# A change to a kernel

A Trainium2 kernel in raw Bass. Each change is traced through the code before it is run; then its result is given, and at the end why.

## The inputs

From the reference program:

~~~python
D_MODEL = 1024
BATCH = 1
SEQ = 512
DEPTH = 2
DEC_BATCH = 8
DEC_SEQ = 4
PAST_LEN = 256
PAGE_SIZE = 128
N_MIXERS = 2
N_ATTN_LAYERS = (DEPTH + 1) // 2
N_SSD_LAYERS = DEPTH // 2
DILATED_GROUPS = ((128, 1), (512, 4), (2048, 16))
ATTN_Q_HEADS = 16
ATTN_KV_HEADS = 4
HEAD_DIM = 128
ATTN_WIDTH = ATTN_Q_HEADS * HEAD_DIM
ATTN_KV_WIDTH = ATTN_KV_HEADS * HEAD_DIM
ATTN_SPLITS = [ATTN_WIDTH] * 3 + [ATTN_KV_WIDTH] * 3 + [ATTN_KV_WIDTH] * 3 + [ATTN_WIDTH]
ATTN_IN_DIM = sum(ATTN_SPLITS)
ROPE_THETA = 10000.0
SSD_D_INNER = 2 * D_MODEL
SSD_HEAD_DIM = 64
SSD_HEADS = SSD_D_INNER // SSD_HEAD_DIM
SSD_GROUPS = 4
SSD_HEADS_PER_GROUP = SSD_HEADS // SSD_GROUPS
SSD_STATE = 128
SSD_CONV = 4
SSD_CHUNK = 128
SSD_CONV_DIM = SSD_D_INNER + 2 * SSD_GROUPS * SSD_STATE
SSD_SPLITS = [SSD_D_INNER, SSD_CONV_DIM, SSD_HEADS]
SSD_IN_DIM = sum(SSD_SPLITS)
NORM_EPS = 1e-6
kernel_name = "hybrid_dilated_swa_mamba2_decoder_step"
_drawn_inputs = setup_inputs
def setup_inputs(seed: int = 0) -> dict:
    key = jax.random.key(seed)
    ks = jax.random.split(key, 20)
    f32 = jnp.float32
    def nrm(k, shape, scale):
        return scale * jax.random.normal(k, shape, f32)
    def kv_shape(win, batch, past):
        return (N_ATTN_LAYERS, batch, min(win, past), 2, ATTN_KV_HEADS, HEAD_DIM)
    dt0 = jnp.exp(jax.random.uniform(ks[15], (N_SSD_LAYERS, SSD_HEADS), f32,
                                     math.log(1e-3), math.log(1e-1)))
    return {
        "x_prompt": nrm(ks[0], (BATCH, SEQ, D_MODEL), 1.0),
        "x_sample": nrm(ks[1], (DEC_BATCH, DEC_SEQ, D_MODEL), 1.0),
        "cache_kv_w128": nrm(ks[2], kv_shape(DILATED_GROUPS[0][0], DEC_BATCH, PAST_LEN), 1.0),
        "cache_kv_w512": nrm(ks[3], kv_shape(DILATED_GROUPS[1][0], DEC_BATCH, PAST_LEN), 1.0),
        "cache_kv_w2048": nrm(ks[4], kv_shape(DILATED_GROUPS[2][0], DEC_BATCH, PAST_LEN), 1.0),
        "state_ssm": nrm(ks[5], (N_SSD_LAYERS, DEC_BATCH, SSD_HEADS, SSD_HEAD_DIM, SSD_STATE), 0.1),
        "state_conv": nrm(ks[6], (N_SSD_LAYERS, DEC_BATCH, SSD_CONV - 1, SSD_CONV_DIM), 1.0),
        "norm_pre": 1.0 + nrm(ks[7], (DEPTH, D_MODEL), 0.05),
        "norm_post": 1.0 + nrm(ks[8], (DEPTH, D_MODEL), 0.05),
        "attn_w_in": nrm(ks[9], (N_ATTN_LAYERS, D_MODEL, ATTN_IN_DIM), D_MODEL ** -0.5),
        "attn_w_out": nrm(ks[10], (N_ATTN_LAYERS, ATTN_WIDTH, D_MODEL), ATTN_WIDTH ** -0.5),
        "ssd_w_in": nrm(ks[11], (N_SSD_LAYERS, D_MODEL, SSD_IN_DIM), D_MODEL ** -0.5),
        "ssd_conv_w": nrm(ks[12], (N_SSD_LAYERS, SSD_CONV, SSD_CONV_DIM), SSD_CONV ** -0.5),
        "ssd_conv_b": nrm(ks[13], (N_SSD_LAYERS, SSD_CONV_DIM), 0.02),
        "ssd_dt_bias": dt0 + jnp.log(-jnp.expm1(-dt0)),
        "ssd_a_log": jnp.log(jax.random.uniform(ks[14], (N_SSD_LAYERS, SSD_HEADS), f32, 1.0, 16.0)),
        "ssd_d": 1.0 + nrm(ks[16], (N_SSD_LAYERS, SSD_HEADS), 0.1),
        "ssd_norm_w": 1.0 + nrm(ks[17], (N_SSD_LAYERS, SSD_D_INNER), 0.05),
        "ssd_w_out": nrm(ks[18], (N_SSD_LAYERS, SSD_D_INNER, D_MODEL), SSD_D_INNER ** -0.5),
    }
def setup_inputs(seed=0):
    import zlib
    import numpy as np
    out = dict(_drawn_inputs(seed))
    spreads = {}
    factors = {}
    for name, (base, spread) in spreads.items():
        noise = np.random.default_rng([zlib.crc32(name.encode()), seed]).standard_normal(out[name].shape)
        drawn = base * np.exp(spread * noise) if base else spread * noise
        out[name] = __import__('jax').numpy.asarray(drawn.astype(out[name].dtype))
    for name, factor in factors.items():
        out[name] = (out[name] * factor).astype(out[name].dtype)
    return out
~~~

## The kernel

This version passes the check below. Parts that the changes do not touch are left out, as marked.

~~~python
from contextlib import ExitStack
import numpy as np
import concourse.bass as bass
from concourse import mybir
F32 = mybir.dt.float32
F32R = mybir.dt.float32r
ALU = mybir.AluOpType
ACT = mybir.ActivationFunctionType
AX = mybir.AxisListType.X
P = 128
D = 1024
KD = D // P
SEQ = 512
NB, NT = 8, 4
# ... lines 15 to 22 left out
NH = 4
PAIR = 2
WINDOWS = ((128, 1), (512, 4), (2048, 16))
NW = len(WINDOWS)
# ... lines 27 to 33 left out
    def sb(self, name, shape, dt=F32):
        return self.ctx.enter_context(self.nc.sbuf_tensor(f"{self.tag}_{name}", shape, dt))
    def ps(self, name, shape, dt=F32):
        return self.ctx.enter_context(self.nc.psum_tensor(f"{self.tag}_{name}", shape, dt))
    def sem(self, name):
        return self.nc.alloc_semaphore(name=f"{self.tag}_{name}")
class Plan:
    def __init__(self, ahead, behind, tiles, banks, unbanked):
        self.ahead, self.behind, self.tiles, self.banks, self.unbanked = ahead, behind, tiles, banks, unbanked
# ... lines 43 to 52 left out
        self.plan, self.head, self.tail, self.base = plan, head, tail, base
# ... lines 54 to 82 left out
def norm_phase(nc, tag, xt, ident, ident_dram, uhi, ulo, pre, src, ring, w_dram, w_at):
    w, whi, wlo = ring
    with ExitStack() as ctx:
# ... lines 86 to 89 left out
        square = m.sb("square", [P, 2, D])
# ... lines 91 to 151 left out
        def _(dve):
            for step in range(TT + 2):
                if step < TT:
# ... lines 155 to 159 left out
                    dve.reciprocal(stats[0:n, i, 1:2], stats[0:n, i, 1:2]).then_inc(inv_ready, 1)
# ... lines 161 to 169 left out
                if step >= 2:
                    i, r = step - 2, ROWS[step - 2]
                    dve.wait_ge(hi_ready, i + 1)
                    dve.tensor_tensor(ulo[:, :, span[i]].rearrange("p (a k) c -> p a k c", a=2),
                                      turned[:, i % 2, :, 0:4 * r].rearrange("p a (k c) -> p a k c", k=4),
                                      uhi[:, :, span[i]].bitcast(F32).rearrange("p (a k) c -> p a k c", a=2),
                                      ALU.subtract).then_inc(lo_ready, 1)
def mix_phase(nc, tag, ring, w_out, part, y_held, y_dram, xt, x_src, ident, post, dst, uhi, ulo, pre=None, nxt=None):
    w, whi, wlo = ring
    with ExitStack() as ctx:
# ... lines 180 to 185 left out
        sums = m.sb("sums", [P, TT, KD])
        stats = m.sb("stats", [P, 6, TT])
        normed = m.sb("normed", [P, 2, D])
        square = m.sb("square", [P, D])
# ... lines 190 to 197 left out
        acc_ready, fm_ready, back_ready, rows_ready = (m.sem(n) for n in ("acc_ready", "fm_ready", "back_ready", "rows_ready"))
# ... lines 199 to 210 left out
        more = PAIR if nxt is not None else 0
# ... lines 212 to 235 left out
        def _(pe):
# ... lines 237 to 250 left out
            def turn(o):
                r = o % PAIR
                pe.wait_ge(fm_ready, o + 1)
                if o >= PAIR:
                    pe.wait_ge(rows_ready, o - 1)
                for i in range(TT):
                    last = pe.transpose(back[0:ROWS[i], r, i // (TT - 1), (i % (TT - 1)) * P:(i % (TT - 1) + 1) * P],
                                        fm[:, r, span[i]], ident[:, :])
                last.then_inc(back_ready, 1)
# ... lines 260 to 279 left out
        def _(act):
# ... lines 281 to 284 left out
            def square_rows(o):
                act.wait_ge(rows_ready, o + 1)
# ... lines 287 to 323 left out
        def _(dve):
            def add_part(o):
# ... lines 326 to 328 left out
                dve.tensor_tensor(two(fm[:, o % PAIR]), halves(acc[:, o % PAIR]), two(part[o]), ALU.add).then_inc(fm_ready, 1)
            def get_rows(o):
# ... lines 331 to 333 left out
                dve.tensor_copy(rows[0:NS, TT - 1, at], back[0:NS, r, 1, 0:P]).then_inc(rows_ready, 1)
# ... lines 335 to 338 left out
            dve.sem_inc(wlo_ready, PAIR)
            for n, k in enumerate(order):
                dve.wait_ge(yhi_ready, n + 1)
                dve.tensor_tensor(ulo[:, k, :], y[k], uhi[:, k, :].bitcast(F32), ALU.subtract).then_inc(ylo_ready, 1)
# ... lines 343 to 355 left out
            dve.tensor_copy(last_rows[0:NS, TT - 1, :], back[0:NS, 1, 1, 0:P]).then_inc(rows_ready, 1)
# ... lines 357 to 361 left out
            steps = 0
            def then(ins):
                nonlocal steps
                steps += 1
                ins.then_inc(stat_step, 1)
                dve.wait_ge(stat_step, steps)
# ... lines 368 to 370 left out
            dve.reciprocal(stats[:, 1, :], stats[:, 1, :]).then_inc(inv_ready, 1)
# ... lines 372 to 375 left out
            for step in range(TT + 3 if pre is not None else TT):
                if step < TT:
                    i, n = step, ROWS[step]
                    dve.scalar_tensor_tensor(out=xt[0:n, i, :], in0=rows[0:n, i, :], scalar=stats[0:n, 2, i:i + 1],
                                             in1=xt[0:n, i, :], op0=ALU.mult, op1=ALU.add).then_inc(h_ready, 1)
                if pre is None:
                    continue
                if 1 <= step <= TT:
# ... lines 384 to 386 left out
                    dve.reciprocal(stats[0:n, 4, i:i + 1], stats[0:n, 4, i:i + 1]).then_inc(inv_ready, 1)
# ... lines 388 to 396 left out
                if step >= 3:
                    i, r = step - 3, ROWS[step - 3]
                    dve.wait_ge(hi_ready, i + 1)
                    dve.tensor_tensor(ulo[:, :, span[i]].rearrange("p (a k) c -> p a k c", a=2),
                                      acc[:, i % 2, :, 0:4 * r].rearrange("p a (k c) -> p a k c", k=4),
                                      uhi[:, :, span[i]].bitcast(F32).rearrange("p (a k) c -> p a k c", a=2),
                                      ALU.subtract).then_inc(lo_ready, 1)
        @block.gpsimd
        def _(pool):
# ... lines 406 to 413 left out
            for o in range(KD, KD + more):
                pool.wait_ge(whi_ready, o - PAIR + 1)
                pool.tensor_tensor(wlo[:, o % PAIR], w[:, o % PAIR], whi[:, o % PAIR].bitcast(F32), ALU.subtract) \
                    .then_inc(next_low, 1)
TILES = NW * (2 + NH) + NH
CH = (P, P, P, 64)
CW = sum(CH)
# ... lines 421 to 426 stand in the diff
    w, j = divmod(t, 2 + NH)
    if j == 0:
# ... lines 429 to 431 left out
    return w * INNER + g * (NH * HD) + (j - 2) * HD
def attn_kind(t):
    if t >= NW * (2 + NH):
        return "G", t - NW * (2 + NH)
# ... lines 436 to 440 left out
SLOT = {(0, 0): 0, (0, 1): 1, (1, 0): 2, (2, 0): 3}
ATTN_AHEAD = {
# ... lines 443 to 452 left out
    10: [("S", 1, 1, 0), ("KT", 0, 0)],
    11: [("KT", 0, 1), ("S", 1, 2, 0)],
    12: [("S", 1, 3, 0)],
    13: [("KT", 0, 2)],
    14: [("KT", 0, 3)],
    15: [("V", 2), ("K", 2), ("X", 2), ("S", 2, 0, 0)],
# ... lines 459 to 471 stand in the diff
    3: [("PT", 2, 2, 0), ("PT", 3, 0, 0), ("PT", 3, 0, 1), ("PT", 3, 1, 0), ("PT", 3, 2, 0)],
}
SCORES = [item for t in range(TILES) for item in ATTN_AHEAD[t] if item[0] == "S"]
ATTN = Plan(ATTN_AHEAD, ATTN_BEHIND, TILES, 2, ("OS", "OT"))
def attention_phase(nc, uhi, ulo, ident, ring, part, yg, w_in_dram, w_out, tables, caches, y_dram, p_kv, s_kv):
    w, whi, wlo = ring
    plan = ATTN
    with ExitStack() as ctx:
# ... lines 480 to 484 left out
        q = m.sb("q", [P, NH, SEQ])
        qs = m.sb("qs", [P, NW, 4, NH, 8])
        k = m.sb("k", [P, SEQ])
# ... lines 488 to 490 left out
        k_rows = m.sb("k_rows", [P, 4, HD])
        new_rows = m.sb("new_rows", [NS, NW, 2, HD])
# ... lines 493 to 505 stand in the diff
        keys_t = m.sb("keys_t", [P, 4, CW])
        probs_s = m.sb("probs_s", [P, SW])
# ... lines 508 to 514 left out
        held_back = m.sem("held_back")
        consts_in = m.sem("consts_in")
# ... lines 517 to 527 left out
        top_ready = m.sem("top_ready")
# ... lines 529 to 539 left out
        s_inv = m.sem("s_inv")
        s_probs = m.sem("s_probs")
        s_turned = m.sem("s_turned")
# ... lines 543 to 549 stand in the diff
        scaled_ready = m.sem("scaled_ready")
        probs_t_ready = m.sem("probs_t_ready")
        head_done = m.sem("head_done")
# ... lines 553 to 562 left out
        def bank(st, item):
            return small[st.place(item)[0]]
        def filled(eng, st, item):
            b, ahead = st.place(item)
            eng.wait_ge(small_ready[b], ahead + 1)
        def free(eng, st, item):
            eng.sem_inc(small_free[st.place(item)[0]], 1)
        def strided(ap, w_, i):
            d = WINDOWS[w_][1]
            if d == 1:
                return ap[:, i * P:(i + 1) * P]
            if d == 4:
                return ap.rearrange("p (m r) -> p r m", r=4)[:, i, :]
            return ap.rearrange("p (m r) -> p r m", r=16)[:, 4 * i:4 * i + 4, :]
        def square(ap, w_):
            return ap.rearrange("p (r m) -> p r m", r=4) if WINDOWS[w_][1] == 16 else ap
        STORES = (6, 6, 12)
        @block.sync
        def _(sp):
# ... lines 582 to 587 left out
            def load_cache(g, s, kv, dst, signal):
                for c, (cache, rows) in enumerate(((0, slice(0, P)), (1, slice(0, P)), (1, slice(P, 2 * P)))):
                    src = caches[cache][0, 4 * s:4 * s + 4, rows, kv, bass.ds(g, 1), :]
                    sp.dma_start(dst[:, :, c, :], src.rearrange("n p g d -> p n (g d)")).then_inc(signal, 16)
                for t in range(NT):
                    src = caches[2][0, 4 * s:4 * s + 4, :, kv, bass.ds(g, 1), :] \
                        .rearrange("n (m r) g d -> r m n (g d)", r=16)[t]
                    sp.dma_start(dst[16 * t:16 * t + 16, :, 3, :], src).then_inc(signal, 16)
# ... lines 596 to 611 left out
            for t in range(PAIR):
                load_w(0, PAIR + t, t)
            sp.dma_start(cos[:, :], tables["cos"]).then_inc(consts_in, 16)
# ... lines 615 to 620 stand in the diff
                    if g is None and t + 2 * PAIR < KD + PAIR:
                        sp.wait_ge(wlo_ready, TILES * NG + t + PAIR + 1)
                        load_w(NG, t + 2 * PAIR, t % PAIR)
# ... lines 624 to 627 left out
                    if t == 4 and st.tail is not None and g is not None:
                        sp.wait_ge(yg_ready, (NH + 4) * (st.tail + 1))
# ... lines 630 to 668 left out
        def _(pe):
# ... lines 670 to 685 left out
            def turn(out, ins, one):
                return pe.matmul(out, ins, one, is_transpose=True, start=True, stop=True)
            def roped(g, t):
                pe.wait_ge(qk_ready, 2 * len(ROPED) * g + 2 * ROPED.index(t) + 2)
            def small_item(st, g, item):
# ... lines 691 to 717 left out
                elif what in ("SC", "SN"):
# ... lines 719 to 722 left out
                    for w_ in range(NW):
                        for ni in range(4):
                            pair = (4 * s + ni) // 2
                            if what == "SC":
                                at = (0, P, 3 * P)[w_]
                                cols = (P, 2 * P, 64)[w_]
                                rhs, o = keys_t[:, ni, at:at + cols], b[32 * ni:32 * ni + 32, at:at + cols]
                            else:
# ... lines 731 to 743 stand in the diff
                        last = turn(b[0:rows, c * P:(c + 1) * P], probs_s[:, c * P:c * P + rows], ident[:, :])
                elif what == "PN":
                    for w_ in range(NW):
                        last = turn(b[0:NS, w_ * P:(w_ + 1) * P],
# ... lines 748 to 759 stand in the diff
                    for j in range(len(UNITS[w_][u])):
                        last = turn(b[:, j * P:(j + 1) * P], probs[:, h, SLOT[w_, u], j * P:(j + 1) * P],
                                            ident[:, :])
# ... lines 763 to 777 left out
            def sample_turn(g, s):
                pe.wait_ge(s_copied, 2 * g + s + 1)
                turn(out_t[s][:, P:2 * P], rows_s[:, :], ident[:, :]).then_inc(s_out, 1)
# ... lines 781 to 817 left out
        def _(act):
# ... lines 819 to 821 left out
            def exps(g, item):
                _, w_, h, u = item
                n = SCORES.index(item)
                act.wait_ge(neg_ready, len(SCORES) * g + n + 1)
# ... lines 826 to 832 left out
            def copied(st, item, dst, src, signal, value):
                filled(act, st, item)
                act.activation(dst, src, ACT.Copy).then_inc(signal, 1)
                act.wait_ge(signal, value)
                free(act, st, item)
            act.sem_inc(whi_ready, PAIR)
            def projected(g, t):
# ... lines 840 to 843 left out
                if what[0] == "V":
# ... lines 845 to 851 left out
                    act.activation(v[:, SEQ:TOK], proj[:, t % PAIR, 1, SEQ - HALF:HALF], ACT.Copy).then_inc(v_ready, 1)
                    act.wait_ge(v_ready, NW * g + what[1] + 1)
                    act.sem_inc(proj_free[t % PAIR], 1)
                if what[0] == "G":
# ... lines 856 to 858 left out
                    act.wait_ge(gates_ready, NH * g + what[1] + 1)
                    act.sem_inc(proj_free[t % PAIR], 1)
            def out_projected(t):
# ... lines 862 to 865 left out
                act.sem_inc(proj_free[t % PAIR], 1)
# ... lines 867 to 871 left out
            def stage(st):
                if st.head is None:
                    split_high()
                for t in range(TILES):
                    if st.head is not None:
# ... lines 877 to 882 stand in the diff
                        if item[0] == "V":
                            w_ = item[1]
                            act.wait_ge(kv_stored, 16 * (sum(STORES) * g + sum(STORES[:w_])))
                            act.wait_ge(head_done, len(HEADS) * g)
                            copied(st, item, v_rows[:, w_], bank(st, item)[:, :].rearrange("p (i d) -> p i d", i=4),
# ... lines 888 to 900 left out
                        elif item[0] == "KT":
                            _, s, ni = item
                            if ni % 2 == 0:
                                if s == 1:
                                    filled(act, st, ("SC", 0))
                                copied(st, item, keys_t[:, ni, :], bank(st, item)[:, 0:CW], keys_ready,
                                       4 * g + 2 * s + ni // 2 + 1)
                        elif item[0] == "SN":
# ... lines 909 to 918 stand in the diff
                            filled(act, st, item)
                            act.wait_ge(s_rows, 2 * g + s)
                            act.activation(cached_t[:, 0:3, :], b[:, 0:3 * P].rearrange("p (c q) -> p c q", c=3), ACT.Copy)
                            act.activation(cached_t[0:64, 3, :], b[0:64, 3 * P:4 * P], ACT.Copy).then_inc(s_turned, 1)
                            act.wait_ge(s_turned, 4 * g + 2 * s + 1)
                            free(act, st, item)
                        elif item[0] == "PN":
                            copied(st, item, new_t[:, :, :],
                                   bank(st, item)[0:NS, 0:NW * P].rearrange("p (w q) -> p w q", w=NW),
# ... lines 928 to 933 left out
                        elif item[0] == "PT":
# ... lines 935 to 937 left out
                            copied(st, item, probs_t[:, n % 2, 0:cols], bank(st, item)[:, 0:cols], probs_t_ready,
                                   len(HEADS) * g + n + 1)
                    if st.head is not None:
# ... lines 941 to 954 stand in the diff
                x = proj[:, r]
                dve.wait_ge(qk_ready, 2 * len(ROPED) * g + 2 * n)
# ... lines 957 to 962 left out
                dve.sem_inc(proj_free[r], 1)
            def blocks(ap, n):
                return ap.rearrange("p (j c) -> p j c", j=n)
            def mask_and_top(st, g, item):
# ... lines 967 to 970 left out
                dst = probs[:, h, SLOT[w_, u], :]
# ... lines 972 to 984 left out
                if w_ == 0:
                    tops = [(1, 3, 0, 512)] if u == 0 else [(3, 4, 0, 256), (0, 1, 256, 384)]
                else:
                    tops = [(0, 4, 0, 512)]
                for a, z, lo, hi in tops:
                    last = dve.tensor_reduce(top[:, w_, a:z, h], blocks(dst[:, lo:hi], z - a), AX, ALU.max)
                last.then_inc(top_ready, 1)
                dve.wait_ge(top_ready, n + 1)
# ... lines 993 to 995 left out
            def sample_top(st, g, s):
                filled(dve, st, ("SC", s))
                dve.tensor_tensor(probs_s[:, 0:CW], bank(st, ("SC", s))[:, 0:CW], mask_s[:, 0:CW], ALU.add) \
                    .then_inc(s_masked, 1)
                filled(dve, st, ("SN", s))
                dve.tensor_tensor(probs_s[:, CW:SW], bank(st, ("SN", s))[:, 0:SW - CW],
                                  mask_s[:, CW + (SW - CW) * s:CW + (SW - CW) * (s + 1)], ALU.add) \
# ... lines 1003 to 1008 left out
                dve.tensor_scalar(stat_s[:, 1:2], stat_s[:, 0:1], -SCALE, None, ALU.mult).then_inc(s_neg, 1)
            def sample_normalise(g, s):
                dve.wait_ge(s_exp, 2 * g + s + 1)
                dve.reciprocal(stat_s[:, 3:4], stat_s[:, 2:3]).then_inc(s_inv, 1)
                dve.wait_ge(s_inv, 2 * g + s + 1)
                dve.tensor_scalar(probs_s[:, :], probs_s[:, :], stat_s[:, 3:4], None, ALU.mult).then_inc(s_probs, 1)
            def sample_gate(g, s):
                dve.wait_ge(s_out, 2 * g + s + 1)
                dve.wait_ge(silu_ready, g + 1)
                for j in range(2):
                    o = out_t[s][:, P:2 * P].rearrange("p (i j h k t) -> p j k h i t", i=2, j=2, h=NH, k=2)[:, j, j]
                    dst = yg[:, :, SEQ + 16 * s:SEQ + 16 * s + 16].rearrange("p h (i j t) -> p j h i t", i=2, j=2)[:, j]
# ... lines 1021 to 1050 stand in the diff
                _, h, w_, u = HEADS[n]
                dst = probs[:, h, SLOT[w_, u], :]
                if w_ == 0:
# ... lines 1054 to 1056 left out
                for a, z, lo, hi in parts:
                    x = blocks(dst[:, lo:hi], z - a)
                    f = factor[:, w_, a:z, h].unsqueeze(2).broadcast_to([P, z - a, (hi - lo) // (z - a)])
                    last = dve.tensor_tensor(x, x, f, ALU.mult)
                last.then_inc(scaled_ready, 1)
            def gate(g, h):
                dve.wait_ge(head_done, len(HEADS) * g + 4 * h + 4)
                dve.tensor_tensor(yg[:, h, 0:SEQ], yg[:, h, 0:SEQ], out_t[h % 2][:, :], ALU.mult).then_inc(yg_ready, 1)
                dve.wait_ge(yg_ready, (NH + 4) * g + 4 + h + 1)
                dve.sem_inc(out_free[h % 2], 1)
            def stage(st):
                h = st.head
                for t in range(TILES):
# ... lines 1070 to 1072 left out
                    for item, g in st.items(t):
                        if item[0] == "S":
                            mask_and_top(st, g, item)
                        elif item[0] == "KT" and item[2] % 2 == 1:
                            _, s, ni = item
                            filled(dve, st, item)
                            if s == 1:
                                filled(dve, st, ("SC", 0))
                            dve.tensor_copy(keys_t[:, ni, :], bank(st, item)[:, 0:CW]).then_inc(keys_odd_ready, 1)
                            dve.wait_ge(keys_odd_ready, 4 * g + 2 * s + ni // 2 + 1)
                            free(dve, st, item)
# ... lines 1084 to 1096 stand in the diff
                                scale(n + 5)
                            if n % 4 == 1 and n > 4:
                                gate(g, n // 4 - 1)
                            if n == len(HEADS) - 1:
                                gate(g, NH - 1)
# ... lines 1102 to 1109 stand in the diff
            def w_low(g, t):
                r = t % PAIR
                pool.wait_ge(whi_ready, TILES * g + t + 1)
                pool.tensor_tensor(wlo[:, r], w[:, r], whi[:, r].bitcast(F32), ALU.subtract).then_inc(wlo_ready, 1)
            def split_low():
                for j in range(KD):
                    pool.wait_ge(part_hi, j + 1)
                    pool.tensor_tensor(ulo[:, j, :], part[:, j, :], uhi[:, j, :].bitcast(F32), ALU.subtract).then_inc(part_lo, 1)
            pool.sem_inc(wlo_ready, PAIR)
            def stage(st):
# ... lines 1120 to 1124 left out
                for t in range(TILES if g is not None else 0):
# ... lines 1126 to 1133 left out
                    if t == 0:
                        pool.wait_ge(masked_ready, len(SCORES) * g)
# ... lines 1136 to 1141 left out
                    dst, new = (k[:, :], ks[:, w_, :]) if what[0] == "K" else (q[:, what[2], :], qs[:, w_, :, what[2], :])
                    d = WINDOWS[w_][1]
                    a, b = straight[:, 0:SEQ], crossed[:, 0:SEQ]
                    if d > 1:
                        dst = dst.rearrange("p (r m) -> p m r", r=d)
                        a, b = (x.rearrange("p (m r) -> p m r", r=d) for x in (a, b))
                    pool.tensor_tensor(dst, a, b, ALU.add).then_inc(qk_ready, 1)
# ... lines 1149 to 1151 left out
                    pool.tensor_tensor(new, a, b, ALU.add).then_inc(qk_ready, 1)
            all_groups(pool, ATTN, stage)
XBC = 6
HG = 8
# ... lines 1156 to 1158 left out
ST = 128
TAPS = 4
PRE = TAPS - 1
# ... lines 1162 to 1185 left out
    at = e * GW + t * P if kind == "Z" else INNER + channel(t, e)
# ... lines 1187 to 1217 left out
        at = 4 * i + 3
# ... lines 1219 to 1225 left out
        for at, item in SCAN:
# ... lines 1227 to 1230 left out
        for at, item in FINISH:
# ... lines 1232 to 1235 left out
    for at, item in SETUP:
# ... lines 1237 to 1247 left out
def ssd_phase(nc, uhi, ulo, ident, ring_w, held_sb, w_in_dram, w_out, tables, params, states, y_dram, p_out, s_out_dram, scratch):
# ... lines 1249 to 1256 left out
    with ExitStack() as ctx:
        m = Mem(nc, ctx, "sd")
        tri = m.sb("tri", [P, P])
        tri_s = m.sb("tri_s", [NS, NS])
        own = m.sb("own", [NS, NB])
        sel = m.sb("sel", [P, NS])
        ones = m.sb("ones", [P, P])
# ... lines 1264 to 1314 left out
        held_back = s("held_back")
        wd_in, consts_in, w_in = s("wd_in"), s("consts_in"), [s(f"w_in{r}") for r in range(PAIR)]
# ... lines 1317 to 1346 left out
        def bank(item, e):
            return small[ring(item, e) % BANKS]
        def filled(eng, item, e):
            n = ring(item, e)
            eng.wait_ge(full[n % BANKS], n // BANKS + 1)
        def hold(eng):
            eng.sem_inc(held_back, 1)
# ... lines 1354 to 1381 left out
        def _(sp):
# ... lines 1383 to 1414 left out
            for _, item, e in SSD_EVENTS:
# ... lines 1416 to 1429 left out
                elif what == "BN":
# ... lines 1431 to 1438 left out
                    if k == 0:
                        src = acs_s_dram[HG * g:HG * (g + 1)].rearrange("h i -> (h i)")
                        dst = bc[:, n % 2].rearrange("p h i -> p (h i)")[:, 0:HG * NS]
                    else:
                        src = acs_p_dram[0, HG * g:HG * (g + 1)].rearrange("h i -> (h i)")
                        dst = bc[:, n % 2].rearrange("p h i -> p (h i)")
# ... lines 1445 to 1450 left out
                elif what == "BD":
# ... lines 1452 to 1455 left out
                    for third, src in enumerate((b_hi, b_lo, b_hi)):
                        row = NB * ST
# ... lines 1458 to 1504 left out
        def _(pe):
            def turn(out, ins, one):
                return pe.matmul(out, ins, one, is_transpose=True, start=True, stop=True)
# ... lines 1508 to 1658 left out
        def _(act):
# ... lines 1660 to 1674 left out
            def first_tap(i):
# ... lines 1676 to 1678 left out
                act.activation(conv[:, n % 2, 0:COMP], raw[:, n % 2, 0:COMP], ACT.Identity,
                               scale=par[:, e % 2, t, NB * PRE:NB * PRE + 1],
# ... lines 1681 to 1846 left out
        def _(dve):
            steps = 0
            def then(ins):
                nonlocal steps
                ins.then_inc(setup, 1)
                steps += 1
                dve.wait_ge(setup, steps)
# ... lines 1854 to 1884 left out
            def tap(i, k):
# ... lines 1886 to 1892 left out
                dve.scalar_tensor_tensor(out=x, in0=raw[:, n % 2, k:k + COMP],
                                         scalar=par[:, e % 2, t, NB * PRE + k:NB * PRE + k + 1],
                                         in1=x, op0=ALU.mult, op1=ALU.add).then_inc(conv_ready, 1)
            dve.sem_inc(wlo_ready, PAIR)
# ... lines 1897 to 1902 left out
            for _, item, e in SSD_EVENTS:
# ... lines 1904 to 1911 left out
                elif what == "YH":
                    dve.wait_ge(part_hi, k + 1)
                    dve.tensor_tensor(ulo[:, k, :], part[k], uhi[:, k, :].bitcast(F32), ALU.subtract).then_inc(part_lo, 1)
# ... lines 1915 to 1920 left out
                elif what == "CB":
                    filled(dve, item, e)
                    dve.wait_ge(consts_in, 16 * SSD_CONSTS)
                    if e:
                        dve.wait_ge(weights_ready, 5 * e)
                    dve.tensor_tensor(cb[:, :, :], bank(item, e)[:, :].rearrange("p (c i) -> p c i", c=LAST),
                                      tri[:, :].unsqueeze(1).broadcast_to([P, LAST, P]), ALU.mult).then_inc(cb_ready, 1)
                elif what == "CS":
                    filled(dve, item, e)
                    dve.tensor_tensor(cb_s[:, :], bank(item, e)[0:NS, 0:NS], tri_s[:, :], ALU.mult).then_inc(cs_ready, 1)
                elif what == "CM":
# ... lines 1932 to 1934 left out
                    dve.tensor_copy(c_own[:, :].rearrange("p (n x) -> p n x", n=NB)[:, :, 0:NT],
                                    xbc[:, e % 2, C_AT, SEQ:TOK].rearrange("p (n t) -> p n t", n=NB)).then_inc(cm_ready, 1)
# ... lines 1937 to 1959 left out
                elif what == "TE":
                    n = 5 * e
                    dve.wait_ge(decay_ready, n + 1)
                    dve.wait_ge(consts_in, 16 * SSD_CONSTS)
# ... lines 1964 to 1970 left out
                    dve.tensor_reduce(to_end[0:NS, n % 2, :], own_te[:, :, :], AX, ALU.add).then_inc(te_s_ready, 1)
# ... lines 1972 to 1984 left out
                elif what == "XP":
                    dve.wait_ge(x_hi_ready, 2 * e + 2)
                    dve.tensor_tensor(x_parts[2 * NS:3 * NS, :], x_end[0:NS, (5 * e) % 2, :], x_parts[0:NS, :].bitcast(F32),
                                      ALU.subtract).then_inc(x_lo_ready, 1)
# ... lines 1989 to 2001 left out
                elif what in ("OS", "YO"):
# ... lines 2003 to 2009 left out
                    if what == "OS":
                        by = grown_s[:, :, :].rearrange("p j t -> p (j t)")
                        dve.tensor_tensor(tmp[:, 0:cols], bank(item, e)[:, 0:cols], by, ALU.mult).then_inc(off_ready, 1)
                    else:
                        by = grown[:, n % 2].rearrange("p j i -> p (j i)")
                        dve.tensor_tensor(tmp[:, :], bank(item, e)[:, :], by, ALU.mult).then_inc(off_ready, 1)
                elif what == "ST":
                    n, c = 5 * e + k, CHUNKS[k]
                    filled(dve, item, e)
                    if c == 0:
                        if e:
                            dve.wait_ge(final_ready, e)
                        dve.tensor_copy(state[:, :], bank(item, e)[:, :]).then_inc(state_ready, 1)
# ... lines 2023 to 2031 left out
                elif what == "HN":
# ... lines 2033 to 2036 left out
                    dve.tensor_tensor(x, x, bank(item, e)[:, :], ALU.add).then_inc(h0_new, 1)
# ... lines 2038 to 2042 left out
                elif what == "SUM":
# ... lines 2044 to 2047 left out
                    dve.tensor_scalar(x, bank(item, e)[:, 0:HALF], 1.0 / GW, EPS, ALU.mult, ALU.add).then_inc(var_ready, 1)
                    dve.wait_ge(var_ready, 2 * e + k + 1)
                    dve.reciprocal(x, x).then_inc(inv_ready, 1)
# ... lines 2051 to 2059 left out
        def _(pool):
# ... lines 2061 to 2081 left out
            for _, item, e in SSD_EVENTS:
# ... lines 2083 to 2122 left out
                elif what == "ZA":
                    pool.wait_ge(squares, 4 * e + 4)
                    pool.tensor_tensor(z[:, 0, :], z[:, 0, :], z[:, 1, :], ALU.add).then_inc(z_summed, 1)
                    pool.tensor_tensor(z[:, 2, :], z[:, 2, :], z[:, 3, :], ALU.add).then_inc(z_summed, 1)
                    pool.wait_ge(z_summed, 3 * e + 2)
                    pool.tensor_tensor(z[:, 0, :], z[:, 0, :], z[:, 2, :], ALU.add).then_inc(z_summed, 1)
def build(nc, x, t, out, scratch):
# ... lines 2130 to 2135 left out
    with nc.sbuf_tensor("ident", [P, P], F32) as ident, \
            nc.sbuf_tensor("uhi", [P, KD, TOK], F32R) as uhi, nc.sbuf_tensor("ulo", [P, KD, TOK], F32R) as ulo:
        with nc.sbuf_tensor("w", [P, PAIR, KD * P], F32) as w, nc.sbuf_tensor("whi", [P, PAIR, KD * P], F32R) as whi, \
                nc.sbuf_tensor("wlo", [P, PAIR, KD * P], F32R) as wlo:
            ring = (w, whi, wlo)
            with nc.cleanup_on_exit():
                with nc.sbuf_tensor("x0", [P, TT, D], F32) as xt:
                    norm_phase(nc, "n0", xt, ident, t["ident"], uhi, ulo, pre[0], source, ring, x["attn_w_in"][0],
                               [attn_columns(r, 0) for r in range(PAIR)])
            with nc.sbuf_tensor("part", [P, KD, TOK], F32) as part, nc.sbuf_tensor("yg", [P, NH, TOK], F32) as yg:
# ... lines 2146 to 2149 left out
                with nc.cleanup_on_exit():
                    first = [ssd_tile(x["ssd_w_in"][0], None, r) for r in range(PAIR)]
                    with nc.sbuf_tensor("x1", [P, TT, D], F32) as xt:
# ... lines 2153 to 2155 left out
            with nc.sbuf_tensor("xbc", [P, 2, XBC, TOK], F32) as xbc, nc.sbuf_tensor("raw", [P, 2, WIDE], F32) as raw, \
                    nc.sbuf_tensor("y", [P, 2, 4, TOK], F32) as y:
# ... lines 2158 to 2161 left out
                with nc.cleanup_on_exit():
                    with nc.sbuf_tensor("x2", [P, TT, D], F32) as xt:
# ... lines 2164 to 2166 left out
def tables():
# ... lines 2168 to 2172 left out
    def z(ok):
        return np.where(ok, 0.0, BIG).astype(np.float32)
    def ones(ok):
        return ok.astype(np.float32)
    i, j = np.arange(P)[:, None], np.arange(P)[None, :]
    masks = np.stack([z(j >= i), z(j <= i), z((j // 32 == i // 32) & (j % 32 <= i % 32))], 1)
    seq, token = i // 32, i % 4
    cached = np.concatenate([j >= token, (np.arange(2 * P)[None, :] % 4) == token,
                             (np.arange(64)[None, :] // 16) == token], 1)
# ... lines 2182 to 2187 stand in the diff
    return {
        "ident": np.eye(P, dtype=np.float32),
        "cos": np.concatenate([cos, cos]).astype(np.float32),
# ... lines 2191 to 2197 stand in the diff
_INS = ["x_prompt", "x_sample", "cache_kv_w128", "cache_kv_w512", "cache_kv_w2048", "state_ssm", "state_conv",
        "norm_pre", "norm_post", "attn_w_in", "attn_w_out", "ssd_w_in", "ssd_conv_w", "ssd_conv_b", "ssd_dt_bias",
        "ssd_a_log", "ssd_d", "ssd_norm_w", "ssd_w_out"]
_OUTS = {
    "y_prompt": (1, SEQ, D), "y_sample": (NB, NT, D),
    "p_kv_w128": (1, 1, 128, 2, NG, HD), "p_kv_w512": (1, 1, SEQ, 2, NG, HD), "p_kv_w2048": (1, 1, SEQ, 2, NG, HD),
# ... lines 2204 to 2226 left out
~~~

## The check

Each version is built for the chip and then run in the instruction-level simulator with its race detector on. The run must end, and the outputs must be finite and agree with the reference within bounds. A version can fail by a data race, a semaphore race, a deadlock, NaN or inf, wrong values, a read of memory that it has not written, or a refusal by the build. The simulator fills memory that was never written with NaN and refuses most reads of bytes that still belong to an earlier tile.

## Change 1, to the kernel above

~~~diff
--- before.py
+++ after.py
@@ -421,6 +421,8 @@
 SW = CW + NW * NS
 SCALE = float(HD) ** -0.5
 MERGE = 9
+GATHER = 4
+SQ = 32
 def attn_columns(t, g):
     if t >= NW * (2 + NH):
         return 3 * INNER + 6 * NG * HD + g * (NH * HD) + (t - NW * (2 + NH)) * HD
@@ -459,13 +461,13 @@
     16: [("S", 2, 1, 0)],
     17: [("S", 2, 2, 0)],
     18: [("S", 2, 3, 0), ("SC", 0)],
-    19: [("SN", 0), ("KT", 1, 0), ("KT", 1, 1), ("KT", 1, 2), ("KT", 1, 3), ("M", 0), ("M", 1), ("M", 2)],
-    20: [("D", 0), ("D", 1), ("D", 2), ("PC", 0), ("PN", 0), ("SC", 1), ("SN", 1)],
-    21: [("OS", 0)],
+    19: [("SN", 0), ("KT", 1, 0), ("KT", 1, 1), ("KT", 1, 2), ("KT", 1, 3), ("M",)],
+    20: [("PC", 0), ("PN", 0), ("SC", 1), ("SN", 1)],
+    21: [("OS", 0), ("F",)],
 }
 HEADS = [("PT", h, w, u) for h in range(NH) for w, u in SLOT]
 ATTN_BEHIND = {
-    0: [("OT", 0), ("PC", 1), ("PN", 1), ("F",)],
+    0: [("OT", 0), ("PC", 1), ("PN", 1)],
     1: [("OS", 1), ("PT", 0, 0, 0), ("PT", 0, 0, 1), ("PT", 0, 1, 0), ("PT", 0, 2, 0)],
     2: [("OT", 1), ("PT", 1, 0, 0), ("PT", 1, 0, 1), ("PT", 1, 1, 0), ("PT", 1, 2, 0), ("PT", 2, 0, 0), ("PT", 2, 0, 1),
         ("PT", 2, 1, 0)],
@@ -493,13 +495,14 @@
         straight = m.sb("straight", [P, TOK])
         crossed = m.sb("crossed", [P, TOK])
         probs = m.sb("probs", [P, NH, 4, 512])
-        top = m.sb("top", [P, NW, 4, NH])
+        spread = m.sb("spread", [P, 4, P])
+        stat = m.sb("stat", [P, 2, NW, 4, NH])
+        top, den = stat[:, 0], stat[:, 1]
+        joined = m.sb("joined", [P, NW, 4, 2, NH])
+        most = m.sb("most", [P, 4, NH])
+        share = m.sb("share", [P, NW, 4, NH])
         neg_top = m.sb("neg_top", [P, NW, 4, NH])
-        den = m.sb("den", [P, NW, 4, NH])
         factor = m.sb("factor", [P, NW, 4, NH])
-        row_top = m.sb("row_top", [NH, NW, SEQ])
-        row_den = m.sb("row_den", [NH, NW, SEQ])
-        row_all = m.sb("row_all", [NH, SEQ])
         probs_t = m.sb("probs_t", [P, 2, 512])
         k_cache = m.sb("k_cache", [P, 4, 4, HD])
         v_cache = m.sb("v_cache", [P, 4, 4, HD])
@@ -543,7 +546,6 @@
         s_rows = m.sem("s_rows")
         s_copied = m.sem("s_copied")
         s_out = m.sem("s_out")
-        rows_ready = m.sem("rows_ready")
         merge = m.sem("merge")
         shift_exp = m.sem("shift_exp")
         factor_ready = m.sem("factor_ready")
@@ -615,6 +617,7 @@
             sp.dma_start(sin[:, :], tables["sin"]).then_inc(consts_in, 16)
             sp.dma_start(masks[:, :, :], tables["masks"]).then_inc(consts_in, 16)
             sp.dma_start(mask_s[:, :], tables["mask_s"]).then_inc(consts_in, 16)
+            sp.dma_start(spread[:, :, :], tables["spread"]).then_inc(consts_in, 16)
             def stage(st):
                 g = st.head
                 for t in range(TILES):
@@ -731,13 +734,16 @@
                                 rhs, o = ks[:, w_, :], b[32 * ni:32 * ni + 32, w_ * NS:(w_ + 1) * NS]
                             last = pe.matmul(o, qs[:, w_, pair].rearrange("p h t -> p (h t)"), rhs, start=True, stop=True)
                 elif what == "M":
-                    pe.wait_ge(top_ready, len(SCORES) * (g + 1))
-                    for i in range(4):
-                        last = turn(strided(b[0:NH, :], item[1], i), top[:, item[1], i, :], square(ident[:, :], item[1]))
-                elif what == "D":
                     pe.wait_ge(probs_ready, len(SCORES) * (g + 1))
                     for i in range(4):
-                        last = turn(strided(b[0:NH, :], item[1], i), den[:, item[1], i, :], square(ident[:, :], item[1]))
+                        for j in range(4):
+                            pe.matmul(b[SQ * i:SQ * (i + 1), 8 * j:8 * (j + 1)], ident[:, j::4], stat[:, :, 0, i, :],
+                                      start=True, stop=True)
+                    for a in range(4):
+                        at = slice(SQ * a, SQ * (a + 1))
+                        for i in range(4):
+                            last = pe.matmul(b[:, SQ + 8 * a:SQ + 8 * (a + 1)], spread[at, i, :], stat[at, :, 2, i, :],
+                                             start=(i == 0), stop=(i == 3))
                 elif what == "PC":
                     pe.wait_ge(s_probs, 2 * g + item[1] + 1)
                     for c, rows in enumerate(CH):
@@ -748,12 +754,15 @@
                                             probs_s[:, CW + w_ * NS:CW + (w_ + 1) * NS], ident[:, :])
                 elif what == "F":
                     pe.wait_ge(merge, MERGE * g + MERGE)
-                    pe.sem_inc(held_back, 1)
-                    for w_ in range(NW):
+                    for i in range(4):
+                        at = slice(SQ * i, SQ * (i + 1))
+                        for j in range(4):
+                            pe.matmul(b[:, NH * i:NH * (i + 1)], spread[at, j, :], share[at, 0, j, :],
+                                      start=(j == 0), stop=(j == 3))
+                    for a in range(4):
                         for i in range(4):
-                            at = (w_ * 4 + i) * NH
-                            row = row_den[:, 2, i * P:(i + 1) * P] if w_ == 2 else strided(row_top[:, w_, :], w_, i)
-                            last = turn(b[:, at:at + NH], row, ident[0:NH, 0:NH])
+                            last = pe.matmul(b[SQ * a:SQ * (a + 1), 4 * NH + NH * i:4 * NH + NH * (i + 1)], ident[:, i::4],
+                                             share[:, 2, a, :], start=True, stop=True)
                 elif what == "PT":
                     _, h, w_, u = item
                     pe.wait_ge(scaled_ready, len(HEADS) * g + HEADS.index(item) + 1)
@@ -877,6 +886,10 @@
                         projected(st.head, t)
                     elif t < KD:
                         out_projected(t)
+                    if t == 20 and st.head is not None:
+                        act.wait_ge(merge, MERGE * st.head + GATHER)
+                        x = joined[:, :, :, 0, :]
+                        act.activation(x, x, ACT.Exp, scale=SCALE).then_inc(shift_exp, 1)
                     if t == 0 and st.tail is not None:
                         act.activation(yg[:, :, :], yg[:, :, :], ACT.Silu).then_inc(silu_ready, 1)
                     for item, g in st.items(t):
@@ -909,10 +922,6 @@
                             act.wait_ge(s_neg, 2 * g + item[1] + 1)
                             act.activation(probs_s[:, :], probs_s[:, :], ACT.Exp, bias=stat_s[:, 1:2], scale=SCALE,
                                            accum_out=stat_s[:, 2:3]).then_inc(s_exp, 1)
-                        elif item[0] in ("M", "D"):
-                            dst = row_top if item[0] == "M" else row_den
-                            copied(st, item, dst[:, item[1], :], bank(st, item)[0:NH, :], rows_ready,
-                                   2 * NW * g + (0 if item[0] == "M" else NW) + item[1] + 1)
                         elif item[0] == "PC":
                             s = item[1]
                             b = bank(st, item)
@@ -941,14 +950,10 @@
                         for item in ATTN_AHEAD.get(t - 1, []):
                             if item[0] == "S":
                                 exps(st.head, item)
-                    if t == 20 and st.head is not None:
-                        g = st.head
-                        act.wait_ge(merge, MERGE * g + 3)
-                        act.activation(row_top[:, :, :], row_top[:, :, :], ACT.Exp, scale=SCALE).then_inc(shift_exp, 1)
             all_groups(act, ATTN, stage)
         @block.vector
         def _(dve):
-            dve.wait_ge(consts_in, 64)
+            dve.wait_ge(consts_in, 80)
             def rotate(g, t):
                 n = ROPED.index(t)
                 r = t % PAIR
@@ -1021,30 +1026,34 @@
                     dve.tensor_tensor(dst, o, dst, ALU.mult).then_inc(yg_ready, 1)
                 dve.wait_ge(yg_ready, (NH + 4) * g + 2 * s + 2)
                 dve.sem_inc(out_free[s], 1)
-            def merge_windows(g):
-                steps = MERGE * g
-                def then(ins, n):
-                    ins.then_inc(merge, 1)
-                    dve.wait_ge(merge, steps + n)
-                dve.wait_ge(rows_ready, 2 * NW * (g + 1))
-                t = row_all[:, :]
-                then(dve.tensor_tensor(t, row_top[:, 0, :], row_top[:, 1, :], ALU.max), 1)
-                then(dve.tensor_tensor(t, t, row_top[:, 2, :], ALU.max), 2)
-                wide = row_all[:, :].unsqueeze(1).broadcast_to([NH, NW, SEQ])
-                then(dve.tensor_tensor(row_top[:, :, :], row_top[:, :, :], wide, ALU.subtract), 3)
+            def merged(ins, g, n):
+                ins.then_inc(merge, 1)
+                dve.wait_ge(merge, MERGE * g + n)
+            def gather(st, g):
+                filled(dve, st, ("M",))
+                b = bank(st, ("M",))
+                merged(dve.tensor_copy(joined[:, 0::2].rearrange("p w r s h -> p w (r s h)"),
+                                       b[:, 0:2 * SQ].rearrange("p (w x) -> p w x", w=2)), g, 1)
+                free(dve, st, ("M",))
+                dve.tensor_copy(joined[:, 1].rearrange("p r s h -> p s r h"), stat[:, :, 1])
+                merged(dve.tensor_tensor(most[:, :, :], top[:, 1], joined[:, 0, :, 0, :], ALU.max), g, 2)
+                merged(dve.tensor_tensor(most[:, :, :], most[:, :, :], joined[:, 2, :, 0, :], ALU.max), g, 3)
+                x = joined[:, :, :, 0, :]
+                merged(dve.tensor_tensor(x, x, most[:, :, :].unsqueeze(1).broadcast_to([P, NW, 4, NH]), ALU.subtract), g, 4)
+            def shares(g):
                 dve.wait_ge(shift_exp, g + 1)
-                then(dve.tensor_tensor(row_den[:, :, :], row_den[:, :, :], row_top[:, :, :], ALU.mult), 4)
-                then(dve.tensor_tensor(t, row_den[:, 0, :], row_den[:, 1, :], ALU.add), 5)
-                then(dve.tensor_tensor(t, t, row_den[:, 2, :], ALU.add), 6)
-                then(dve.reciprocal(t, t), 7)
-                then(dve.tensor_tensor(row_top[:, 0:2, :], row_top[:, 0:2, :], wide[:, 0:2, :], ALU.mult), 8)
-                then(dve.tensor_tensor(row_den[:, 2, :].rearrange("p (r m) -> p m r", r=16),
-                                       row_top[:, 2, :].rearrange("p (m r) -> p m r", r=16),
-                                       t.rearrange("p (m r) -> p m r", r=16), ALU.mult), 9)
+                tops, dens = joined[:, :, :, 0, :], joined[:, :, :, 1, :]
+                x = most[:, :, :]
+                merged(dve.tensor_tensor(dens, dens, tops, ALU.mult), g, 5)
+                merged(dve.tensor_tensor(x, dens[:, 0], dens[:, 1], ALU.add), g, 6)
+                merged(dve.tensor_tensor(x, x, dens[:, 2], ALU.add), g, 7)
+                merged(dve.reciprocal(x, x), g, 8)
+                merged(dve.tensor_tensor(share[:, :, :, :], tops, x.unsqueeze(1).broadcast_to([P, NW, 4, NH]), ALU.mult), g, 9)
             def get_factors(st, g):
                 filled(dve, st, ("F",))
-                dve.tensor_copy(factor[:, :, :, :].rearrange("p w i h -> p (w i h)"),
-                                bank(st, ("F",))[:, 0:NW * 4 * NH]).then_inc(factor_ready, 1)
+                dve.tensor_copy(factor[:, 1], share[:, 1])
+                dve.tensor_copy(factor[:, 0::2].rearrange("p w i h -> p w (i h)"),
+                                bank(st, ("F",))[:, 0:2 * 4 * NH].rearrange("p (w x) -> p w x", w=2)).then_inc(factor_ready, 1)
                 dve.wait_ge(factor_ready, g + 1)
                 free(dve, st, ("F",))
             def scale(n):
@@ -1084,13 +1093,14 @@
                         elif item[0] == "SN":
                             dve.wait_ge(s_turned, 4 * g + 2 * item[1])
                             sample_top(st, g, item[1])
+                        elif item[0] == "M":
+                            gather(st, g)
                         elif item[0] == "F":
-                            sample_gate(g, 0)
                             get_factors(st, g)
                             for n in range(6):
                                 scale(n)
-                        elif item[0] == "OT" and item[1] == 1:
-                            sample_gate(g, 1)
+                        elif item[0] == "OT":
+                            sample_gate(g, item[1])
                         elif item[0] == "PT":
                             n = HEADS.index(item)
                             if n + 5 >= 6 and n + 5 < len(HEADS):
@@ -1102,8 +1112,8 @@
                     if t == 19 and h is not None:
                         sample_normalise(h, 0)
                     if t == 20 and h is not None:
+                        shares(h)
                         sample_normalise(h, 1)
-                        merge_windows(h)
             all_groups(dve, ATTN, stage)
         @block.gpsimd
         def _(pool):
@@ -2182,6 +2192,7 @@
     new, new_token = np.arange(NS)[None, :] // NT, np.arange(NS)[None, :] % NT
     fresh = [(new == 4 * s + seq) & ((new_token <= token) if w == 0 else (new_token == token))
              for s in range(2) for w in range(NW)]
+    spread = np.stack([j == 4 * (i % 32) + q for q in range(4)], 1)
     tri = i <= j
     si, sj = np.arange(NS)[:, None], np.arange(NS)[None, :]
     tri_s = (si <= sj) & (si // NT == sj // NT)
@@ -2191,7 +2202,7 @@
         "sin": np.concatenate([sin, -sin]).astype(np.float32),
         "masks": masks,
         "mask_s": z(np.concatenate([cached] + fresh, 1)),
-        "tri": ones(tri), "tri_s": ones(tri_s), "ones": np.ones((P, P), np.float32),
+        "spread": ones(spread), "tri": ones(tri), "tri_s": ones(tri_s), "ones": np.ones((P, P), np.float32),
         "own": ones(si // NT == np.arange(NB)[None, :]),
         "sel": np.tile(np.eye(NS, dtype=np.float32), (P // NS, 1)),
     }
~~~

### Trace

1. Hunks in order.
- `GATHER = 4`, `SQ = 32` are added.
- The schedule merges `M` 0..2 and `D` 0..2 into one `("M",)` at t=19. `("F",)` moves from the tail's t=0 to the head's t=21.
- SBUF loses `row_top`, `row_den` and `row_all`. It gains `spread`, `stat` (views `top`, `den`), `joined`, `most` and `share`.
- Semaphore `rows_ready` goes. A fifth DMA is added on `consts_in`.
- PE gets new `M` and `F` matmuls, and `held_back` is no longer raised in `F`.
- ACT moves the Exp at t=20 ahead of the items and drops the M/D copies.
- DVE waits for 80, and gains `gather` and `shares`. `sample_gate(g, 0)` moves to `OT`.
- `tables()` gains `spread`.

2. Space. The removed rows cost 6 + 6 + 2 KiB per partition. `spread` costs 4*128*4 = 2 KiB, and the other new tiles are a few hundred bytes each. The total falls.

3. Constants. `cos`, `sin`, `masks`, `mask_s` and `spread` give 5*16 = 80, matching `dve.wait_ge(consts_in, 80)`. PE reads `spread` without its own wait. However, `M` waits `probs_ready` for all scores, those exps wait on `neg_ready`, and DVE raises that chain only after 80. Ordered. No other printed line waits on `consts_in` in this phase.

4. Does the window 0 mapping of `M` hold? Window 0 tile i, partition p is token 128i+p. `ident[:, j::4]` is [128, 32], and output row q of quadrant i takes p = 4q+j. That is token 4(32i+q)+j, so partition m = 32i+q and residue j, which is window 1's layout. For i=3, j=2, q=31: p=126, token 510, m=127, r=2. Columns 8j+4s+h match `joined`'s (r, s, h).

5. Window 2: by `strided`, tile i, partition 32a+m' is token 16m'+4i+a. `spread[p, i, m]` is one at m = 4(p%32)+i, so row 4m'+i of the block for a receives it: token 4(4m'+i)+a. Correct. Accumulation runs over i with `start=(i == 0)`. One group finishes before the next `start` clears the bits, and finished data stay in place. The zeros added to other rows are harmless, since every `stat` value is finite.

6. `F` inverts this. `spread[at, j, :]` with `share[at, 0, j, :]` sends m=32i+q, r=j to p=4q+j of tile i. `ident[:, i::4]` with `share[:, 2, a, :]` sends m=4q+i, r=a to partition 32a+q of tile i. The columns NH*i and 16+NH*i match the copy of `b[:, 0:32]` into `factor[:, 0::2]`. Window 1 is copied directly. Values hold.

7. Could PE matmuls collide with each other? In `M` the slices `at` = 0, 32, 64, 96 put K=32 in four row groups, all writing bank b over every quadrant; `F`'s first loop does the same. The Trainium skill's PSUM page says different row tiles may not access one bank at the same time, and reports error 1004 at four or more fp32 columns. Here there are 8 and 4. Nothing but queue order separates a=0's last matmul from a=1's first. On silicon this is a real hazard that no printed line closes. Whether the simulator's detector models collisions inside one PE queue is not shown; each group writes its own columns, so no bytes are shared. This stays open.

8. Are the shapes legal? `stat[:, :, 0, i, :]` is [P, 2, 4] as moving operand against a 2-D output of 8 columns. Element counts agree, but whether the builder demands equal ranks is not shown. Four-dimensional DVE patterns such as `share` and the broadcast of `most` have the rank of `sample_gate`'s existing operands. The new DVE operands all start at partition 0, and only one DVE input ever comes from PSUM.

9. `gather` by hand, g=0. `filled` waits for M. The copy from b raises merge to 1 and waits, then the bank is freed. The copy to `joined[:, 1]` has no increment, but steps 2 and 3 wait behind it on the strict DVE FIFO before step 4 reads it. Step 4 subtracts, merge=4. ACT waits `MERGE * 0 + GATHER` = 4, runs Exp in place, shift_exp=1. `shares` waits 1 and takes merge through 5..9. `F` waits 9. For g=3: 31, 36. Counts agree.

10. Deadlock around t=19? PE `M` waits `probs_ready` for ("S",2,3,0), whose exp ACT issues at t=19 after its items (SN 0, KT 1 0, KT 1 2). Those need PE's SN and KT, issued before `M`. DVE issues that score's maximum and negative at t=18. PE's KT 1 2 already needs a bank that ACT frees after `projected(19)`, so PE cannot have left that projection behind `M`. No cycle.

11. t=20 and 21. ACT's wait for merge 4 precedes PC 0, while DVE completes `gather` without PC 0. DVE's SN 1 waits s_turned 4g+2 from PC 0 and PN 0, which ACT copies after its Exp. Then `shares` finds shift_exp met, and `F` follows. DVE frees F's bank in `get_factors`. No wait points backwards.

12. The ring loses five banked items per group. `st.place` and the Stage code are left out, so how an odd count is carried over between groups cannot be settled here.

13. `sample_gate(g, 0)` now runs at OT 0. It waits `s_out` from the turn and `silu_ready`, which ACT raises at t=0 before its items. It precedes s=1, so `yg_ready` counts keep their order.

14. Reuse. The next group's exps overwrite `den` only after ACT passed merge 4, by which point M and the window 1 copy have read it. `joined` is rewritten after `shift_exp` was waited for. `share` is rewritten after `F` was seen full. `factor` is written and read by DVE in order, and `scale(0..5)` at t=21 follows `factor_ready` and, through M, every exp.

15. `held_back` in `F`: no printed line waits on it, so its removal strands nothing visible.

16. Weighing. Arithmetic, counts and orderings close. The open risks are the row tiles in one bank (B), then the operand rank (H) and the unseen ring parity (D). The riskiest new access is ACT's in-place Exp on `joined`, closed by `act.wait_ge(merge, MERGE * st.head + GATHER)`. The row-tile writes are ordered in one queue to disjoint columns, so the forecast leans to a pass in the simulator.

Verdict before the run: it passes the check (chance of passing: 67 in 100).

### Result

The version failed with a data race.

~~~text
PsumBankConflict: PSUM bank conflict (core 0): PE WRITE(at_small1) and the earlier PE WRITE(at_small1) both use PSUM bank 5, partitions 0-31, and nothing orders them: the earlier instruction is PE instruction #1199 and engine PE is only synchronized with PE instructions through #1163. PSUM collision: two Tensor Engine matmuls from different row tiles (stationary operands at SBUF partitions 0 and 32, tiling mode 32x128) write the same PSUM bank quadrant (partitions 0-127 and 0-127) without ordering. The PE array runs different row tiles of one tiling mode concurrently; on trn2 this is NRT error 1004 (PSUM_COLLISION) at 4 or more fp32 columns per matmul and silently wrong sums at 1-2 columns.
Prior Instruction I-2213 :  PE Matmult out=[dt.float32@at_small1_set+32:[[512, 128], [1, 8]]] in=[dt.float32@at_stat_set+44:[[96, 32], [48, 2], [1, 4]], dt.float32@at_spread_set+384:[[512, 32], [1, 128]]] start_tensor_calc=False stop_tensor_calc=True tile_size=(32, 128) tile_position=(0, 0) 
Current Instruction I-2214 :  PE Matmult out=[dt.float32@at_small1_set+40:[[512, 128], [1, 8]]] in=[dt.float32@at_stat_set+3104:[[96, 32], [48, 2], [1, 4]], dt.float32@at_spread_set+16384:[[512, 32], [1, 128]]] start_tensor_calc=True stop_tensor_calc=False tile_size=(32, 128) tile_position=(32, 0) 
~~~

## Trying a fix

Step 7 found it. In `M`, I-2213 (tile_position (0, 0)) and I-2214 ((32, 0)) both write `at_small1`, bank 5, while PE is synchronized only through #1163. `F`'s first loop has the same slip. Each row tile needs a completion wait before the next begins.

~~~diff
--- before.py
+++ after.py
@@ -547,4 +547,5 @@
         s_copied = m.sem("s_copied")
         s_out = m.sem("s_out")
+        tile_done = m.sem("tile_done")
         merge = m.sem("merge")
         shift_exp = m.sem("shift_exp")
@@ -745,4 +746,7 @@
                             last = pe.matmul(b[:, SQ + 8 * a:SQ + 8 * (a + 1)], spread[at, i, :], stat[at, :, 2, i, :],
                                              start=(i == 0), stop=(i == 3))
+                        if a < 3:
+                            last.then_inc(tile_done, 1)
+                            pe.wait_ge(tile_done, 7 * g + a + 1)
                 elif what == "PC":
                     pe.wait_ge(s_probs, 2 * g + item[1] + 1)
@@ -758,6 +762,8 @@
                         at = slice(SQ * i, SQ * (i + 1))
                         for j in range(4):
-                            pe.matmul(b[:, NH * i:NH * (i + 1)], spread[at, j, :], share[at, 0, j, :],
-                                      start=(j == 0), stop=(j == 3))
+                            last = pe.matmul(b[:, NH * i:NH * (i + 1)], spread[at, j, :], share[at, 0, j, :],
+                                             start=(j == 0), stop=(j == 3))
+                        last.then_inc(tile_done, 1)
+                        pe.wait_ge(tile_done, 7 * g + 3 + i + 1)
                     for a in range(4):
                         for i in range(4):
~~~

Every row tile now completes before a different one starts, and `F`'s full-height matmuls also follow the last row tile. Each group adds three increments in `M` and four in `F`, so the waits run from 7g+1 to 7g+7 and all concern earlier PE work: no deadlock. `tile_done` takes the place of the removed `rows_ready`. What remains is a fault hidden behind this one, in the unseen ring code or in the values of the new merge. Chance of passing: 80 in 100.

The patched version passed the check.

The run shows that the completion waits remove the conflict reported in `M`. The failing run stopped before any conflict in `F` was reported, so the waits in its first loop rest on the same rule, and no conflict is reported there with them. The patched version was not run on a chip. It cures the fault and gives up the overlap between row tiles. `if a < 3` leaves `M`'s last tile without a wait of its own, and none is needed before `F`'s row tiles: `F` waits for `merge`, which `gather` raises only after it has seen `M`'s bank full. No run tested the wait before `F`'s full-height matmuls alone, so its need is not proven.

## Why change 1 failed

The rule, from the Trainium skill's PSUM page: TensorE writes from different row tiles of one tiling mode into one bank and quadrant need a wait or an explicit drain between them, whatever columns they write. Before the change, the operands of `M` and `D` spanned all partitions and those of the old `F` began at partition 0, so no two row tiles met. A chip would be harmed as well: that page measured error 1004 at 4 or more fp32 columns.

The trace in hindsight. Step 7 reached the place, the rule and the right column counts, then left open whether the detector models the rule and added that "each group writes its own columns, so no bytes are shared". Step 16 went wrong by turning that into a lean to a pass: "ordered in one queue to disjoint columns". The PSUM page's collision goes by bank and quadrant, not by address. With `at = slice(SQ * a, SQ * (a + 1))` and the full-partition output `b[:, ...]` both printed, the fault was certain at the first `M`.

Step 9 closes the `joined[:, 1]` copy by "the strict DVE FIFO". The VectorE page says that this order does not make a read after a write safe. What helps there are the intervening operations and their `merge` waits.

The patched version keeps the operand ranks questioned in step 8 and the ring count of step 12; both passed the simulator.

To carry over. When a change slices the contraction of matmuls to fewer than 128 partitions at different starts, check whether the resulting row tiles of one tiling mode write the same PSUM bank and quadrant with no wait or explicit drain between them; queue order and disjoint columns do not separate them.
